# A change to a kernel

A Trainium2 kernel in Tile. Each change is traced through the code before it is run; then its result is given, and at the end why.

## The inputs

From the reference program:

~~~python
D_MODEL = 1024
BATCH = 1
SEQ = 256
DEPTH = 1
D_MIX = 2 * D_MODEL
D_SSD = D_MIX // 2
D_SC = D_MIX - D_SSD
SSD_HEADDIM = 64
SSD_HEADS = D_SSD // SSD_HEADDIM
SSD_GROUPS = 4
SSD_HPG = SSD_HEADS // SSD_GROUPS
SSD_STATE = 128
SSD_CONV = 4
D_XBC = D_SSD + 2 * SSD_GROUPS * SSD_STATE
CHUNK = 128
SC_GROUPS = 16
SC_CONV = 3
N_META = 16
META_PAD = CHUNK - N_META
IN_COLS = D_SSD + D_XBC + SSD_HEADS + 3 * D_SC
N_EXPERT_GROUPS = 4
EXPERTS_PER_GROUP = 4
N_EXPERTS = N_EXPERT_GROUPS * EXPERTS_PER_GROUP
TOP_K = 2
D_EXPERT = 512
EPS = 1e-6
kernel_name = "hymba_ssd_shortconv_hier_moe_block"
_drawn_inputs = setup_inputs
def setup_inputs(seed: int = 0) -> dict:
    key = jax.random.key(seed)
    ks = jax.random.split(key, 24)
    f32 = jnp.float32
    nrm = lambda k, shp, s: (jax.random.normal(k, shp, f32) * s)
    dt0 = jnp.exp(jax.random.uniform(ks[6], (DEPTH, SSD_HEADS), f32, np.log(1e-3), np.log(1e-1)))
    return {
        "x": jax.random.normal(ks[0], (BATCH, SEQ, D_MODEL), f32),
        "meta_tokens": nrm(ks[1], (N_META, D_MODEL), 1.0),
        "norm_mix": 1.0 + nrm(ks[2], (DEPTH, D_MODEL), 0.02),
        "w_in": nrm(ks[3], (DEPTH, D_MODEL, IN_COLS), D_MODEL ** -0.5),
        "ssd_conv_w": nrm(ks[4], (DEPTH, SSD_CONV, D_XBC), SSD_CONV ** -0.5),
        "ssd_conv_b": nrm(ks[5], (DEPTH, D_XBC), 0.02),
        "dt_bias": dt0 + jnp.log(-jnp.expm1(-dt0)),
        "A_log": jnp.log(jax.random.uniform(ks[7], (DEPTH, SSD_HEADS), f32, 1.0, 16.0)),
        "D_skip": 1.0 + nrm(ks[8], (DEPTH, SSD_HEADS), 0.1),
        "ssd_norm": 1.0 + nrm(ks[9], (DEPTH, D_SSD), 0.02),
        "sc_conv_w": nrm(ks[10], (DEPTH, SC_CONV, D_SC), SC_CONV ** -0.5),
        "sc_norm": 1.0 + nrm(ks[11], (DEPTH, D_SC), 0.02),
        "w_out": nrm(ks[12], (DEPTH, D_MIX, D_MODEL), D_MIX ** -0.5),
        "norm_ffn": 1.0 + nrm(ks[13], (DEPTH, D_MODEL), 0.02),
        "router_group_w": nrm(ks[14], (DEPTH, D_MODEL, N_EXPERT_GROUPS), D_MODEL ** -0.5),
        "router_group_b": nrm(ks[15], (DEPTH, N_EXPERT_GROUPS), 0.01),
        "router_expert_w": nrm(ks[16], (DEPTH, D_MODEL, N_EXPERTS), D_MODEL ** -0.5),
        "router_expert_b": nrm(ks[17], (DEPTH, N_EXPERTS), 0.01),
        "expert_w_gate": nrm(ks[18], (DEPTH, N_EXPERTS, D_MODEL, D_EXPERT), D_MODEL ** -0.5),
        "expert_w_up": nrm(ks[19], (DEPTH, N_EXPERTS, D_MODEL, D_EXPERT), D_MODEL ** -0.5),
        "expert_w_down": nrm(ks[20], (DEPTH, N_EXPERTS, D_EXPERT, D_MODEL), D_EXPERT ** -0.5),
        "norm_final": 1.0 + nrm(ks[21], (D_MODEL,), 0.02),
    }
def setup_inputs(seed=0):
    import zlib
    import numpy as np
    out = dict(_drawn_inputs(seed))
    spreads = {}
    factors = {'ssd_conv_b': 2.734,
     'ssd_norm': 2.791,
     'sc_norm': 4.348,
     'norm_ffn': 3.066,
     'router_group_b': 64.0,
     'router_expert_b': 6.744,
     'norm_final': 7.586}
    for name, (base, spread) in spreads.items():
        noise = np.random.default_rng([zlib.crc32(name.encode()), seed]).standard_normal(out[name].shape)
        drawn = base * np.exp(spread * noise) if base else spread * noise
        out[name] = __import__('jax').numpy.asarray(drawn.astype(out[name].dtype))
    for name, factor in factors.items():
        out[name] = (out[name] * factor).astype(out[name].dtype)
    return out
~~~

## The kernel

This version passes the check below. Parts that the changes do not touch are left out, as marked.

~~~python
import concourse.bass as bass
import concourse.tile as tile
from concourse import mybir
from concourse._compat import with_exitstack
from contextlib import ExitStack, nullcontext
F32 = mybir.dt.float32
F32R = mybir.dt.float32r
BF = mybir.dt.bfloat16
I32 = mybir.dt.int32
AF = mybir.ActivationFunctionType
OP = mybir.AluOpType
AX = mybir.AxisListType
PSUM = bass.MemoryType.PSUM
DRAM = bass.MemoryType.DRAM
L, NM, S, D = 272, 16, 256, 1024
# ... lines 16 to 22 stand in the diff
    return bass.AP(tensor=ap.tensor, offset=ap.offset + offset, ap=dims)
@with_exitstack
def body(ctx, tc, x, meta_tokens, norm_mix, w_in, ssd_conv_w, ssd_conv_b, dt_bias, A_log, D_skip,
         ssd_norm, sc_conv_w, sc_norm, w_out, norm_ffn, router_group_w, router_group_b,
# ... lines 27 to 29 left out
    V, A, G, T = nc.vector, nc.scalar, nc.gpsimd, nc.tensor
    ctx.enter_context(tc.manual_schedule())
    cp = ctx.enter_context(tc.tile_pool(name="consts", bufs=1))
    ps = ctx.enter_context(tc.tile_pool(name="psum", bufs=2, space=PSUM))
    dr = ctx.enter_context(tc.tile_pool(name="dram", bufs=1, space=DRAM))
    ring = ctx.enter_context(tc.tile_pool(name="ring", bufs=RING))
    def dump(name, ap):
        if dbg is not None and name in dbg:
            nc.sync.dma_start(dbg[name], ap)
    def slot(name, pool=None):
        return (pool or ring).tile([128, 2048], F32, name=name, tag="S")
    def bank(tag, name):
        return ps.tile([128, 512], F32, name=name, tag=tag, bufs=2)
    acc = [[ps.tile([128, 512], F32, name="acc%d%d" % (b, n), bufs=1) for n in range(2)] for b in range(2)]
    CH = [("B", 2048), ("C", 2560), ("xs0", 1024), ("xs1", 1536), ("z0", 0), ("z1", 512),
          ("c0", 4112), ("h0", 5136), ("b0", 3088), ("c1", 4624), ("h1", 5648), ("b1", 3600)]
    NIN = 2 * len(CH)
    NW = NIN + 8
    stream, home = {}, {}
    nload = [0, 0]
    def load(n, pool=None):
        for j in range(nload[0], min(nload[0] + n, NW + 96)):
            nload[0] += 1
            if pool is None:
                nload[1] += 1
            home[j] = pool
            w = slot("w%d" % j, pool)
            if j < NIN:
                w = w.rearrange("p (k c) -> p k c", k=KT)
                q = 2 if j == 0 else 1
                for i in range(q):
                    nc.sync.dma_start(w[:, :, i * (256 // q):(i + 1) * (256 // q)],
                                      raw(w_in, CH[j // 2][1] + 256 * (j % 2) + i * (256 // q),
                                          [[6160, 128], [128 * 6160, KT], [1, 256 // q]]))
            elif j < NW:
                w = w.rearrange("p (k c) -> p k c", k=2)
                nc.sync.dma_start(w, raw(w_out, (j - NIN) * 256 * D, [[D, 128], [128 * D, 2], [1, D]]))
            else:
                pair, r = divmod(j - NW, 12)
                kind, q = divmod(r, 4)
                src = (expert_w_gate, expert_w_up, expert_w_down)[kind]
                w = w.rearrange("p (s c) -> p s c", s=2)
                for c in range(0, 1024, 512 if j == NW + 95 else 1024):
                    n = 512 if j == NW + 95 else 1024
                    nc.sync.dma_start(w[:, :, c:c + n], raw(src, 2 * pair * D * 512 + 1024 * q + c,
                                                            [[4096, 128], [D * 512, 2], [1, n]]))
            stream[j] = w
    idt = cp.tile([128, 128], F32, name="idt")
    eps = cp.tile([128, 1], F32, name="eps")
    sl = cp.tile([128, CAP], F32, name="sl")
    gf = cp.tile([128, KT], F32, name="gf")
    rk = cp.tile([128, 2, NE], F32, name="rk")
    comb = cp.tile([128, 2, NE], F32, name="comb")
    G.iota(sl, pattern=[[1, CAP]], base=-1024, channel_multiplier=0, allow_small_or_imprecise_dtypes=True)
    fcol = cp.tile([128, KT], F32, name="fcol")
    lg = cp.tile([128, 2, 20], F32, name="lg")
    cnt = cp.tile([128, 2, 5, 4], F32, name="cnt")
    selg = cp.tile([128, 2, 4], F32, name="selg")
    eu = ExitStack()
    up = eu.enter_context(tc.tile_pool(name="upool", bufs=1, side="right"))
    es = ExitStack()
    bp = es.enter_context(tc.tile_pool(name="bconsts", bufs=1))
    wk = es.enter_context(tc.tile_pool(name="bwork", bufs=2))
    def small(name, cols=L):
        return wk.tile([128, L], F32, name=name, tag="s", bufs=3)[:, :cols]
    v = {}
    xt = slot("xt").rearrange("p (b d) -> p b d", b=2)
    sA = slot("sA")
    gmix, mt = sA[:, 0:1024], sA[:NM, 1024:2048]
    st = slot("sB")
    pr, jp, half, half2 = (st[:, 128 * i:128 * i + 128] for i in range(4))
    selr = st[:, 512:768].rearrange("p (a c) -> p a c", a=2)
    wdt = st[:, 768:896].rearrange("p (k c) -> p k c", k=KT)
    wdp = st[:, 1024:2048].rearrange("p (k c) -> p k c", k=KT)
    sC = slot("sC")
# ... lines 105 to 112 stand in the diff
    nc.sync.dma_start(xt[:, 1, :], raw(x, 128 * D, [[D, 128], [1, D]]))
    nc.sync.dma_start(wdt, raw(w_in, 3072, [[6160, 128], [128 * 6160, KT], [1, 16]]))
    load(1)
    dtb = bp.tile([16, 1], F32, name="dtb")
    nc.sync.dma_start(dtb, raw(dt_bias, 0, [[1, 16], [1, 1]]))
    row = lambda p, n: raw(p, 0, [[128, n], [1, 128]])
# ... lines 119 to 125 stand in the diff
    nc.sync.dma_start(dsk, raw(D_skip, 0, [[1, 2], [2, 8]]))
    nc.sync.dma_start(gf, raw(norm_ffn, 0, [[KT, 128], [1, KT]]))
    nc.sync.dma_start(fcol, raw(norm_final, 0, [[KT, 128], [1, KT]]))
    nc.sync.dma_start(wgr, raw(router_group_w, 0, [[4, 128], [512, KT], [1, 4]]))
    nc.sync.dma_start(wer, raw(router_expert_w, 0, [[16, 128], [2048, KT], [1, 16]]))
    rbias = bp.tile([128, 20], F32, name="rbias")
    nc.sync.dma_start(rbias[:, 0:4], raw(router_group_b, 0, [[0, 128], [1, 4]]))
    nc.sync.dma_start(rbias[:, 4:20], raw(router_expert_b, 0, [[0, 128], [1, 16]]))
    V.memset(eps, EPS)
    warm = bp.tile([128, 1], F32, name="warm")
    A.activation(warm, eps, AF.Sqrt)
    G.iota(jp, pattern=[[1, 128]], base=0, channel_multiplier=-1, allow_small_or_imprecise_dtypes=True)
    G.iota(half[:2], pattern=[[1, 128]], base=64, channel_multiplier=-64, allow_small_or_imprecise_dtypes=True)
    G.iota(mask[:, 0:256], pattern=[[1, 256]], base=16, channel_multiplier=-1, allow_small_or_imprecise_dtypes=True)
    G.iota(mask[:, 256:400], pattern=[[1, 144]], base=0, channel_multiplier=-1, allow_small_or_imprecise_dtypes=True)
    lowm = bp.tile([128, 4, 4], F32, name="lowm")
    G.iota(lowm, pattern=[[1, 4], [-1, 4]], base=0, channel_multiplier=0, allow_small_or_imprecise_dtypes=True)
# ... lines 143 to 151 stand in the diff
    V.memset(mean[:, 1], 0.0)
    V.memset(mean[0:64, 1, 0:16], 1.0 / 64)
    V.memset(mean[64:128, 1, 16:32], 1.0 / 64)
    V.tensor_scalar(idt, jp, 0.0, None, op0=OP.is_equal)
    V.tensor_scalar(upper, jp, 0.0, None, op0=OP.is_ge)
    V.tensor_scalar(nupper, jp, 0.0, -1.0, op0=OP.is_ge, op1=OP.mult)
    V.tensor_scalar(below, jp, 0.0, None, op0=OP.is_lt)
    sup = bp.tile([128, 128], BF, name="sup")
    V.tensor_scalar(sup, jp, 0.0, None, op0=OP.is_gt)
    uh = up.tile([128, KT, L], F32R, name="uh")
    ul = up.tile([128, KT, L], F32R, name="ul")
    rows_of = {0: (xt[:, 0], 128, NM), 1: (xt[:, 1], 128, NM + 128), 2: (mt, NM, 0)}
    un, rr = {}, {}
    un01 = slot("un")
# ... lines 166 to 174 stand in the diff
        src, rows, _ = rows_of[b]
        V.reciprocal(rr[b][:rows], rr[b][:rows])
        V.scalar_tensor_tensor(un[b][:rows], src, rr[b][:rows], gmix[:rows], op0=OP.mult, op1=OP.mult)
    def x_part(b):
        for n in range(2):
            T.matmul(acc[b][n], idt, xt[:, b, 512 * n:512 * (n + 1)], start=True, stop=False, skip_group_check=True)
    def u_turn(b):
        _, rows, t0 = rows_of[b]
        ps_ = []
        for q in range(2):
            p = bank(("pj", "m")[q], "up").rearrange("p (k t) -> p k t", k=4)[:, :, :rows]
            for i in range(4):
                k = 4 * q + i
                T.transpose(p[:, i], un[b][:rows, k * 128:(k + 1) * 128], idt[:rows, :rows])
            ps_.append(p)
        for q, p in enumerate(ps_):
            A.activation(uh[:, 4 * q:4 * q + 4, t0:t0 + rows], p, AF.Copy)
        return ps_
    def u_low(b, ps_):
        _, rows, t0 = rows_of[b]
        for q, p in enumerate(ps_):
            V.tensor_tensor(ul[:, 4 * q:4 * q + 4, t0:t0 + rows], p,
                            uh[:, 4 * q:4 * q + 4, t0:t0 + rows].bitcast(F32), op=OP.subtract)
# ... lines 198 to 201 left out
    NU = len(units)
    units += [("o", NIN + k // 2, k, 0) for k in range(16)]
    at = {(u[0], u[2]): i for i, u in enumerate(units)}
    parts = {}
    def split_hi(i):
        if i >= len(units) or i in parts:
# ... lines 208 to 213 left out
        f = slot("f%d" % i).bitcast(F32R)
        h, l = f[:, 0:1024], f[:, 1024:2048]
        if name != "o":
            h, l = (t.rearrange("p (k c) -> p k c", k=KT) for t in (h, l))
        A.activation(h, src, AF.Copy)
# ... lines 219 to 227 stand in the diff
        name, j, c, _ = units[i]
        src, h, l = parts[i][:3]
        (G if on_pool(name, c) else V).tensor_tensor(l, src, h.bitcast(F32), op=OP.subtract)
        if name == "o":
            yh, yl = parts[i][3:]
            V.tensor_tensor(yl, yt(c), yh.bitcast(F32), op=OP.subtract)
    def project(i):
        name, j, c, t0 = units[i]
        _, wh, wl = parts.pop(i)
        p = bank("pj", "p_%s_%d" % (name, c))[:, :L - t0]
        n = 0
        for st_, mv in ((wh, uh), (wh, ul), (wl, uh)):
            for k in range(KT):
                T.matmul(p, st_[:, k, :], mv[:, k, t0:], start=(n == 0), stop=(n == 3 * KT - 1))
                n += 1
        return p
    def out_product(i, b, ns=(0, 1)):
        wh, wl, yh, yl = parts[i][1:]
        for st_, mv in ((yh, wh), (yl, wh), (yh, wl)):
            for n in ns:
                T.matmul(acc[b][n], st_[:, 128 * b:128 * (b + 1)], mv[:, 512 * n:512 * (n + 1)],
                         start=False, stop=False, skip_group_check=True)
# ... lines 250 to 258 stand in the diff
        for b in range(2):
            T.transpose(tp[:, 16 * b:16 * b + 16], araw[:, 128 * b:128 * (b + 1)], idt[:16, :16])
        T.transpose(tp[:16, 32:48], araw[:, 256:272], idt[:16, :16])
# ... lines 262 to 264 left out
        V.scalar_tensor_tensor(ab, at_, -1.0, at_, op0=OP.mult, op1=OP.max)
        A.activation(ee, ab, AF.Exp, scale=-1.0)
    def dt_softplus(n):
        hp = ab
        if n == 0:
            V.tensor_scalar(s2, ee, 2.0, None, op0=OP.add)
            V.reciprocal(s2, s2)
            V.tensor_mul(s2, s2, ee)
            V.tensor_mul(zz, s2, s2)
            V.tensor_scalar(hp, zz, 1.0 / 17, None, op0=OP.mult)
        else:
# ... lines 276 to 287 stand in the diff
        T.matmul(kp[:, 32:48], nupper, dA[:, 1], start=True, stop=True)
        T.matmul(kp[:16, 48:64], nones, dA[:, 1], start=True, stop=False)
        T.matmul(kp[:16, 48:64], nupper[:16, :16], dA[:16, 2], start=False, stop=True)
        T.matmul(kp[:16, 256:368], dA[:, 0], upper[:, 16:128], start=True, stop=True)
        T.matmul(kp[:16, 368:496], dA[:, 1], upper, start=True, stop=True)
        T.matmul(kp[:16, 496:512], dA[:, 1], ones, start=True, stop=False)
        T.matmul(kp[:16, 496:512], dA[:16, 2], upper[:16, :16], start=False, stop=True)
        aT = wk.tile([128, 512], F32, name="r", tag="r")[:16, :S]
# ... lines 296 to 298 left out
        adr = dr.tile([16, S], F32, name="adr")
        nc.sync.dma_start(adr, aT)
        for a in range(2):
            v["abc", a] = slot("abc%d" % a).rearrange("p (h q) -> p h q", h=8)
            nc.sync.dma_start(v["abc", a], raw(adr, 8 * S * a, [[0, 128], [S, 8], [1, S]]))
        dump("dtt", dtt)
        dump("aT", aT)
    dcol = bp.tile([128, 8], F32, name="dcol")
    col = bp.tile([128, 128], F32, name="col")
    sel = bp.tile([128, 2, 128], F32R, name="sel")
    wr = bp.tile([128, KT, 32], F32, name="wr")
    four = bp.tile([128, 32], F32, name="four")
# ... lines 311 to 321 left out
        V.tensor_scalar(mask, mask, 0.0, None, op0=OP.is_ge)
    def columns2():
        V.tensor_scalar(half2[:2], half[:2], 64.0, None, op0=OP.is_ge)
        V.tensor_scalar(half[:2], half[:2], 128.0, None, op0=OP.is_lt)
# ... lines 326 to 330 left out
    def columns5():
        V.tensor_reduce(four, idt.rearrange("p (a c) -> p c a", a=4), axis=AX.X, op=OP.add)
        V.tensor_copy(selr[:, 0], four[:, 0:1].to_broadcast([128, 128]))
        V.tensor_copy(selr[:, 1, 0:64], four[:, 0:1].to_broadcast([128, 64]))
        V.tensor_copy(selr[:, 1, 64:128], four[:, 16:17].to_broadcast([128, 64]))
        V.tensor_copy(sel, selr)
    def columns3():
        V.tensor_tensor(wr[:, :, 0:4], wgr, gfr[:, :, None].to_broadcast([128, KT, 4]), op=OP.mult)
        V.tensor_tensor(wr[:, :, 4:20], wer, gfr[:, :, None].to_broadcast([128, KT, 16]), op=OP.mult)
        V.memset(wr[:, :, 20:32], 0.0)
        V.tensor_scalar(lowm, lowm, 0.0, 2e-38, op0=OP.is_le, op1=OP.mult)
    def xs_(t):
        return v["xs", t // 4][:, t % 4]
    def yt(t, n=1):
        y = v["y", t // 8]
        return y[:, t % 8] if n == 1 else y[:, t % 8:t % 8 + n]
    def cb_part(g):
        Ct, cbm = v["Ct"], v["cbm"]
        p = bank("m", "cbp")
        T.matmul(p[:, 0:256], Bt[:, g, 0:128], Ct[:, g], start=True, stop=True)
        T.matmul(p[:, 256:400], Bt[:, g, 128:256], Ct[:, g, 112:256], start=True, stop=True)
        T.matmul(p[:16, 400:416], Bt[:, g, 256:272], Ct[:, g, 240:256], start=True, stop=True)
# ... lines 353 to 358 stand in the diff
        T.transpose(p[:16, 2], xs_(t)[:, 256:272], idt)
        f = slice(128 * t, 128 * (t + 1))
        V.tensor_tensor(v["xdt"][:, 0:2, f].rearrange("p b (h d) -> p b h d", h=2),
                        p[:, 0:2].rearrange("p b (h d) -> p b h d", h=2),
                        dtt[:, 0:2, 2 * t:2 * t + 2][:, :, :, None].to_broadcast([128, 2, 2, 64]), op=OP.mult)
        V.tensor_tensor(v["xdt2"][:, f].rearrange("p (h d) -> p h d", h=2),
                        p[:16, 2].rearrange("p (h d) -> p h d", h=2),
                        dtt[:16, 2, 2 * t:2 * t + 2][:, :, None].to_broadcast([16, 2, 64]), op=OP.mult)
    def decay2():
        seg2 = v["seg2"]
        for a in range(2):
            V.tensor_tensor(seg2[:, 8 * a:8 * a + 8], v["abc", a][:16, :, 240:256],
                            kk[:16, 48 + 8 * a:56 + 8 * a][:, :, None].to_broadcast([16, 8, 16]), op=OP.add)
        V.tensor_scalar(seg2, seg2, 0.0, None, op0=OP.min)
        A.activation(seg2, seg2, AF.Exp)
    def decay(g):
        seg = v["seg", g % 2]
        for i in range(4):
            h = 4 * g + i
            a = v["abc", h // 8][:, h % 8]
            V.tensor_scalar(seg[:, i, 0:112], a[:, 0:112], kk[:, h:h + 1], 0.0, op0=OP.add, op1=OP.min)
            V.tensor_scalar(seg[:, i, 112:256], a[:, 112:256], kk[:, 16 + h:17 + h], 0.0, op0=OP.add, op1=OP.min)
            V.tensor_scalar(seg[:, i, 256:400], a[:, 112:256], kk[:, 32 + h:33 + h], 0.0, op0=OP.add, op1=OP.min)
    def decay_exp(g):
        A.activation(v["seg", g % 2], v["seg", g % 2], AF.Exp)
    def decay_cb(g):
        seg, seg2, cbm = v["seg", g % 2], v["seg2"], v["cbm"]
        V.tensor_tensor(seg, seg, cbm[:, g, 0:400][:, None, :].to_broadcast([128, 4, 400]), op=OP.mult)
        V.tensor_tensor(seg2[:, 4 * g:4 * g + 4], seg2[:, 4 * g:4 * g + 4],
                        cbm[:16, g, 400:416][:, None, :].to_broadcast([16, 4, 16]), op=OP.mult)
    def y_part(g):
        seg, seg2, xdt, xdt2 = v["seg", g % 2], v["seg2"], v["xdt"], v["xdt2"]
        yp = bank("m", "yp").rearrange("p (t q) -> p t q", t=2)
        for tt in range(2):
            t = 2 * g + tt
            for w in range(3):
                for hf in range(2):
# ... lines 396 to 401 left out
                    elif w == 1:
                        T.matmul(o[:, 112:256], xdt[:, 1, f], seg[:, i, 256:400], start=False, stop=False,
                                 tile_position=tpos)
                    else:
                        T.matmul(o[:, 240:256], xdt2[:, f], seg2[:, 4 * g + i], start=False, stop=True,
                                 tile_position=tpos)
# ... lines 408 to 418 left out
    def sums(key, t, n, kind):
        q = bank("m", "nq")[:, :S]
        for i in range(4):
            for a in range(n):
                T.matmul(q[32 * i:32 * i + 32], mean[:, kind], v["ysq", t // 8][:, t % 8 + n * i + a], start=(a == 0), stop=(a == n - 1),
                         tile_position=(0, 32 * i))
        r = small("nr", S)
        A.activation(r, q, AF.Sqrt, bias=eps)
# ... lines 427 to 429 left out
        V.tensor_tensor(rl, r, rh.bitcast(F32), op=OP.subtract)
        rr[key] = (rh, rl)
    def scaled(key, t, n, kind, i, gcol):
        q = bank("m", "nb")[:, :S]
        rows = slice(32 * i, 32 * i + 32)
# ... lines 435 to 481 left out
    B, C, X0, Z = at["B", 0], at["C", 0], at["xs0", 0], at["z0", 0]
# ... lines 483 to 496 left out
    before(Z + 1, 0, decay2)
    for g in range(4):
        s_ = Z + 1 + 3 * g
# ... lines 500 to 503 left out
    before(Z + 13, 0, z_silu)
    before(Z + 14, 0, y_gate, 0)
    before(Z + 15, 0, y_gate, 1)
    before(Z + 16, 0, squares, 0, 4)
    before(Z + 17, 0, squares, 4, 4)
    before(Z + 18, 0, sums, "ssd", 0, 2, 0)
    for i in range(4):
        before(Z + 20 + i, 0, scaled, "ssd", 0, 2, 0, i, gssd)
    before("c1", 2, sums, 0, 8, 1, 1)
    for i in range(4):
        before(at["h1", i], 0, scaled, 0, 8, 1, 1, i, gsc)
    before("o", 2, sums, 1, 12, 1, 1)
    for i in range(4):
        before("o", 4 + i, scaled, 1, 12, 1, 1, i, gsc[:, 4:8])
    END = len(units)
# ... lines 519 to 525 stand in the diff
    def hold(i):
        for first_, _, *a in HELD:
            if first_ == i and a:
                w = slot("h%d" % len(v))
                v[a[0]] = w if len(a) == 1 else w[:, 0:a[1] * a[2]].rearrange("p (a b) -> p a b", a=a[1])
        if i == C:
            v["Ct"] = v["CX"][:, 0:1024].rearrange("p (g t) -> p g t", g=4)
            v["xdt2"] = v["CX"][:16, 1024:2048]
# ... lines 534 to 539 stand in the diff
        load(max(0, min(left(k) for k in range(i + 1, END + 1)) - nload[1]))
    u_rstd(2)
    u_rstd(0)
# ... lines 543 to 598 left out
    ss = bp.tile([128, 2, 2], F32, name="ssh")
    rs = bp.tile([128, 2], F32, name="rsh")
# ... lines 601 to 612 left out
    def h_rstd(b):
# ... lines 614 to 616 left out
        A.activation(hh[:, b], hh[:, b], AF.Copy, scale=rs[:, b:b + 1])
    def logits(b, q):
        if q == 0:
            lp[b] = bank("pj", "lp")
        for i in range(4):
            T.matmul(lp[b][32 * i:32 * i + 32, 0:128], wr[:, 4 * q + i], hT[b, q][:, 128 * i:128 * i + 128],
                     start=(q == 0), stop=(q == 1), tile_position=(0, 32 * i))
# ... lines 624 to 626 left out
    def logits_sum(b):
        T.matmul(rp[:, 32 * b:32 * b + 32], part[b], four, start=True, stop=True)
        V.scalar_tensor_tensor(lg[:, b], rp[:, 32 * b:32 * b + 20], rs[:, b:b + 1], rbias, op0=OP.mult, op1=OP.add)
    def places(b):
        l5 = lg[:, b].rearrange("p (s i) -> p s i", i=4)
        gt = small("gt", 80).rearrange("p (s i j) -> p s i j", i=4, j=4)
        V.tensor_tensor(gt, l5[:, :, None, :].to_broadcast([128, 5, 4, 4]),
                        l5[:, :, :, None].to_broadcast([128, 5, 4, 4]), op=OP.subtract)
        V.tensor_tensor(gt, gt, lowm[:, None].to_broadcast([128, 5, 4, 4]), op=OP.is_ge)
        V.tensor_reduce(cnt[:, b], gt, axis=AX.X, op=OP.add)
        V.scalar_tensor_tensor(mem[:, b].rearrange("p (g i) -> p g i", g=4), cnt[:, b, 1:5], 1.5,
                               cnt[:, b, 0][:, :, None].to_broadcast([128, 4, 4]), op0=OP.is_lt, op1=OP.is_gt)
    def ranks(b):
        p = rp[:, 64 + 16 * b:80 + 16 * b]
        T.matmul(p, sup, mem[:, b], start=True, stop=(b == 0))
        if b:
            T.matmul(p, onesb, mem[:, 0], start=False, stop=True)
        V.scalar_tensor_tensor(rk[:, b], mem[:, b], -1024.0, p, op0=OP.mult, op1=OP.add)
# ... lines 645 to 681 stand in the diff
            T.matmul(wp[:, 0:128], idt, idt, start=True, stop=True)
    for i in last:
        out_product(i, 0)
# ... lines 685 to 692 left out
    for i in last[:2]:
        out_product(i, 1, (1,))
        load(1)
    for q in range(2):
        logits(0, q)
    logits_part(0)
# ... lines 699 to 705 stand in the diff
    wp = bank("m", "wp")
    busy(2)
    h_turn(1, 1)
    ranks(0)
# ... lines 710 to 721 stand in the diff
    pick(P, 0, 1)
    for b in range(2):
        T.matmul(rp[0:1, 96:112], onesb[:, 0:1], mem[:, b], start=(b == 0), stop=(b == 1))
    most = cp.tile([1, 1], F32, name="most")
# ... lines 726 to 731 stand in the diff
    dump("hh", hh)
    def refill(n):
# ... lines 734 to 751 stand in the diff
            T.matmul(o[64 * s:64 * s + 64], X[:, 128 * k + 64 * s:128 * k + 64 * s + 64], w[:, s, c],
                     start=first_, stop=last_, tile_position=(0, 64 * s))
    def turned(hb):
        hbk = hb.rearrange("p (m k) -> p k m", k=4)
# ... lines 756 to 762 stand in the diff
        Yh = wk.tile([128, 512], F32R, name="Yh", tag="Yh")
        Yl = wk.tile([128, 512], F32R, name="Yl", tag="Yl")
        A.activation(Yh, y, AF.Copy, scale=ws)
        V.scalar_tensor_tensor(Yl, y, ws, Yh.bitcast(F32), op0=OP.mult, op1=OP.subtract)
        return Yh, Yl
    def scatter(b, n, PT, Y, stop=False):
        for part in Y:
            T.matmul(acc[b][n], PT[:, 128 * b:128 * (b + 1)], part, start=False,
                     stop=stop and part is Y[-1], skip_group_check=True)
    def fin_part(q):
        p = bank("pj", "fp")
        for i in range(4):
            T.matmul(p[:, 128 * i:128 * i + 128], on1, dg[:, 4 * q + i], start=True, stop=True)
        V.tensor_copy(fin.rearrange("p (m k) -> p k m", k=KT)[:, 4 * q:4 * q + 4],
# ... lines 777 to 786 stand in the diff
    rem = [wk.tile([128, 512], F32R, name="rem", tag=t).bitcast(BF) for t in ("Yh", "Yl")]
    for b in range(2):
        A.activation(hparts[0][b], hh[:, b], AF.Copy)
        V.tensor_tensor(hh[:, b], hh[:, b], hparts[0][b], op=OP.subtract)
        A.activation(hparts[1][b], hh[:, b], AF.Copy)
        V.tensor_tensor(rem[b], hh[:, b], hparts[1][b], op=OP.subtract)
    for b in range(2):
        A.activation(hparts[2][b], rem[b], AF.Copy)
    def gather3(P, X, q):
        p = bank("pj", "xp").rearrange("p (k t) -> p k t", k=4)
        for i in range(4):
            for j in range(3):
# ... lines 799 to 806 stand in the diff
        for i in range(n):
            free.append(home[done[0]])
            done[0] += 1
        refill(n)
    def over():
        with tc.For_i(0, NE // 2, 1) as iv:
            w = []
            for kind, src in enumerate((expert_w_gate, expert_w_up, expert_w_down)):
                for q in range(4):
                    wt = slot("over%d%d" % (kind, q), free[len(w)]).rearrange("p (s c) -> p s c", s=2)
                    for e in range(2):
                        a = src[0, bass.ds(iv * 2 + e, 1)].rearrange("e a b -> (e a b)").rearrange("(p m) -> p m", p=128)
# ... lines 819 to 838 stand in the diff
                    for k in range(KT):
                        half_product(g, Xo.rearrange("p k t -> p (k t)"), w[4 * kind + k // 2], k,
                                     slice(k % 2 * 512, k % 2 * 512 + 512), k == 0, k == KT - 1)
                    if kind == 0:
                        A.activation(hbo, g, AF.Silu)
                    else:
                        V.tensor_mul(hbo, hbo, g)
                hdo = turned(hbo)
                for n in range(2):
                    y = bank("m", "yd")
                    for k in range(4):
                        half_product(y, hdo, w[8 + k], k, slice(512 * n, 512 * n + 512), k == 0, k == 3)
                    Y = weighed(y, wso, n)
                    for b in range(2):
# ... lines 853 to 860 stand in the diff
        last = pair == 7
        Xf = X.rearrange("p k t -> p (k t)")
        for kind in range(2):
            g = bank("pj", "gu")
            for k in range(KT):
                half_product(g, Xf, w_of(pair, kind, k // 2), k, slice(k % 2 * 512, k % 2 * 512 + 512), k == 0,
                             k == KT - 1)
                if k % 2:
                    used(1)
# ... lines 870 to 904 stand in the diff
        ys = [bank("m", "yd") for n in range(2)]
        for k in range(4):
            w = w_of(pair, 2, k)
            for n in range(2):
                half_product(ys[n], hd, w, k, slice(512 * n, 512 * n + 512), k == 0, k == 3)
            used(1)
        if last:
            break
        Y = weighed(ys[0], ws, 0)
        def rest(PT=PT, ws=ws, y=ys[1], Y=Y):
            for b in range(2):
                scatter(b, 0, PT, Y)
            return weighed(y, ws, 1)
        keep = []
# ... lines 919 to 925 stand in the diff
        scatter(b, 0, PT, Y[:1])
    for b in range(2):
        scatter(b, 0, PT, Y[1:], True)
        scatter(b, 1, PT.bitcast(F32), [Y1], True)
    def norm_part(b, c0, w):
        c = slice(c0, c0 + w)
        V.scalar_tensor_tensor(oo[:, b, c], acc[b][c0 // 512][:, c0 % 512:c0 % 512 + w], s3[:, b:b + 1], fin[:, c],
                               op0=OP.mult, op1=OP.mult)
        (nc.sync, A)[c0 // 512].dma_start(raw(out, b * 128 * D + c0, [[D, 128], [1, w]]), oo[:, b, c])
    def squares_of(b, n):
        A.activation(oo[:, b, 512 * n:512 * n + 512], acc[b][n], AF.Square, accum_out=s4[:, b, n:n + 1])
    def root(b):
        A.activation(s3[:, b:b + 1], s4[:, b, 1:2], AF.Sqrt, bias=s4[:, b, 0:1], scale=1.0 / D)
    def first_sum(b):
        V.tensor_scalar(s4[:, b, 0:1], s4[:, b, 0:1], 1.0 / D, EPS, op0=OP.mult, op1=OP.add)
# ... lines 941 to 944 left out
    V.reciprocal(s3[:, 0:1], s3[:, 0:1])
# ... lines 946 to 952 left out
    V.reciprocal(s3[:, 1:2], s3[:, 1:2])
# ... lines 954 to 973 left out
~~~

## The check

Each version is built for the chip and then run in the instruction-level simulator with its race detector on. The run must end, and the outputs must be finite and agree with the reference within bounds. A version can fail by a data race, a semaphore race, a deadlock, NaN or inf, wrong values, a read of memory that it has not written, or a refusal by the build. The simulator fills memory that was never written with NaN and refuses most reads of bytes that still belong to an earlier tile. Tile gives a tile its slot at its first write; tiles of one tag take their slots in the order in which the code first writes them, while other ready work may be reordered; a deadlock over slots is found when the kernel is built. The race detector takes semaphore waits and drains, with what follows from them, as order. Queue order serves between TensorE's matmuls and transposes, except in the row-tile case below; on another engine it does not order a compute instruction's write after an earlier compute instruction's read, whatever the distance. It also counts as data races, when nothing orders them, two engines on one PSUM bank and 32-partition quadrant, reads included; two matmuls from different row tiles of one tiling mode into one bank and quadrant; and two Pool instructions in which different Q7 cores both read or both write the same 16 partitions, the cores being counted from each operand's start partition. A wait on an engine's compute instruction covers its earlier compute instructions. Most reads of SBUF or PSUM bytes last written under another tensor's name are refused, padding included.

## Change 1, to the kernel above

~~~diff
--- before.py
+++ after.py
@@ -16,7 +16,7 @@
 KT = 8
 NE, CAP = 16, 64
 EPS = 1e-6
-RING, RING2 = 21, 2
+RING, RING2 = 21, 3
 def on_pool(name, c):
     return name not in ("o", "dt") and c % 2 == (name != "c1")
 def raw(ap, offset, dims):
@@ -105,8 +105,8 @@
     Bt = sC[:, 0:1088].rearrange("p (g t) -> p g t", g=4)
     mask = sC[:, 1088:1488]
     upper, nupper, below = (sC[:, 1488 + 128 * i:1616 + 128 * i] for i in range(3))
-    wgr = bp.tile([128, KT, 4], F32, name="wgr")
-    wer = bp.tile([128, KT, 16], F32, name="wer")
+    wer = st[:, 896:1024].rearrange("p (k c) -> p k c", k=KT)
+    wgr = sC[:, 1872:1904].rearrange("p (k c) -> p k c", k=KT)
     nc.sync.dma_start(mt, meta_tokens)
     nc.sync.dma_start(xt[:, 0, :], raw(x, 0, [[D, 128], [1, D]]))
     nc.sync.dma_start(gmix, raw(norm_mix, 0, [[0, 128], [1, D]]))
@@ -119,7 +119,8 @@
     for p, a, n in ((ssd_conv_b, 0, 16), (ssd_conv_w, 16, 64), (sc_conv_w, 80, 24), (ssd_norm, 104, 8),
                     (sc_norm, 112, 8), (norm_ffn, 120, 8)):
         nc.sync.dma_start(pr[a:a + n, :], row(p, n))
-    alog = bp.tile([128, 16], F32, name="alog")
+    alog, ea, ones, nones = (sC[:, 1904 + 16 * i:1920 + 16 * i] for i in range(4))
+    norms = bp.tile([128, 6], F32, name="norms")
     nc.sync.dma_start(alog, raw(A_log, 0, [[0, 128], [1, 16]]))
     load(5)
     dsk = bp.tile([2, 8], F32, name="dsk")
@@ -143,9 +144,7 @@
     G.memset(wdp, 0.0)
     onesb = bp.tile([128, 128], BF, name="onesb")
     V.memset(onesb, 1.0)
-    ones = bp.tile([128, 16], F32, name="ones")
     V.memset(ones, 1.0)
-    nones = bp.tile([128, 16], F32, name="nones")
     V.memset(nones, -1.0)
     mean = bp.tile([128, 2, 32], F32, name="mean")
     V.memset(mean[:, 0], 1.0 / 256)
@@ -166,9 +165,9 @@
     def u_rstd(b):
         src, rows, _ = rows_of[b]
         un[b] = mt if b == 2 else un01[:, 1024 * b:1024 * b + 1024]
-        ss = bp.tile([128, 1], F32, name="ss%d" % b)
+        ss = norms[:, b:b + 1]
         A.activation((un01[:, 1024:2048] if b == 2 else un[b])[:rows], src, AF.Square, accum_out=ss[:rows])
-        r = bp.tile([128, 1], F32, name="rs%d" % b)
+        r = norms[:, 3 + b:4 + b]
         A.activation(r[:rows], ss[:rows], AF.Sqrt, bias=eps[:rows], scale=1.0 / D)
         rr[b] = r
     def u_scale(b):
@@ -219,9 +218,8 @@
         parts[i] = [src, h, l]
         if name == "o":
             yh = wk.tile([128, S], F32R, name="yh", tag="yh", bufs=3)
-            yl = wk.tile([128, S], F32R, name="yl", tag="yl", bufs=3)
             A.activation(yh, yt(c), AF.Copy)
-            parts[i] += [yh, yl]
+            parts[i] += [yh, yt(c).bitcast(F32R)]
     def split_lo(i):
         if i >= len(units):
             return
@@ -250,9 +248,6 @@
     araw = sA[:16, 0:L]
     tm = sA[:, 288:528]
     at_, ab, ee, s2, zz = (tm[:, 48 * i:48 * i + 48] for i in range(5))
-    ea = bp.tile([128, 16], F32, name="ea")
-    dtt = bp.tile([128, 3, 16], F32, name="dtt")
-    dA = bp.tile([128, 3, 16], F32, name="dA")
     kk = bp.tile([128, 64], F32, name="kk")
     def dt_turn():
         tp = bank("m", "tp")
@@ -276,12 +271,13 @@
             for c in ((15, 13, 11, 9), (7, 5, 3))[n - 1]:
                 V.scalar_tensor_tensor(hp, hp, 1.0 / c, zz, op0=OP.add, op1=OP.mult)
     def dt_last():
-        hp = ab
+        hp, dtt, dA = ab, v["dtt"], v["dA"]
         V.scalar_tensor_tensor(hp, hp, 1.0, s2, op0=OP.add, op1=OP.mult)
         V.tensor_scalar(at_, at_, 0.0, None, op0=OP.max)
         V.scalar_tensor_tensor(dtt.rearrange("p b h -> p (b h)"), hp, 2.0, at_, op0=OP.mult, op1=OP.add)
         V.scalar_tensor_tensor(dA, dtt, -1.0, ea[:, None, :].to_broadcast([128, 3, 16]), op0=OP.mult, op1=OP.mult)
     def dt_sums():
+        dtt, dA = v["dtt"], v["dA"]
         kp = bank("m", "kp")
         T.matmul(kp[:, 0:16], nupper, dA[:, 0], start=True, stop=True)
         T.matmul(kp[:, 16:32], below, dA[:, 0], start=True, stop=True)
@@ -353,6 +349,7 @@
         V.tensor_mul(cbm[:, g, 0:400], p[:, 0:400], mask)
         V.tensor_mul(cbm[:16, g, 400:416], p[:16, 400:416], upper[:16, :16])
     def xdt_part(t):
+        dtt = v["dtt"]
         p = bank("m", "xT").rearrange("p (b f) -> p b f", b=4)
         for b in range(2):
             T.transpose(p[:, b], xs_(t)[:, 128 * b:128 * (b + 1)], idt)
@@ -519,7 +516,7 @@
     HELD = [(0, 0), (0, C + 4), (0, X0 + 3), (0, C + 6), (C, Z + 13, "CX"), (C + 3, Z + 13, "CB"), (C + 3, Z + 4),
             (C + 3, Z + 10), (X0, Z + 7, ("xs", 0), 4, L), (X0 + 4, Z + 13, ("xs", 1), 4, L),
             (X0 + 3, Z + 13, "xdt", 2, D), (Z, Z + 15, "zs", 8, S), (Z + 4, at["o", 7], ("y", 0), 8, S),
-            (at["h0", 0], at["o", 15], ("y", 1), 8, S), (Z + 1, Z + 13, ("seg", 0), 4, 400),
+            (at["h0", 0], END, ("y", 1), 8, S), (Z + 1, Z + 13, ("seg", 0), 4, 400),
             (Z + 1, Z + 13, ("seg", 1), 4, 400), (Z + 16, Z + 18, ("ysq", 0), 8, S),
             (at["b0", 0], at["o", 2], ("ysq", 1), 8, S), (at["c0", 0], at["b0", 0], "cc0", 4, 258),
             (at["c1", 0], at["b1", 0], "cc1", 4, 258), (END, END)] + 3 * [(0, END)] + [(0, at["h1", 0]), (0, 0)]
@@ -534,6 +531,8 @@
         if i == C + 3:
             v["cbm"] = v["CB"][:, 0:1664].rearrange("p (g q) -> p g q", g=4)
             v["seg2"] = v["CB"][:16, 1664:1920].rearrange("p (h q) -> p h q", h=16)
+            v["dtt"], v["dA"] = (v["CB"][:, 1920 + 48 * a:1968 + 48 * a].rearrange("p (b h) -> p b h", b=3)
+                                 for a in range(2))
     def fill(i):
         used = lambda k: min((k + 1) // 2, NW)
         left = lambda k: RING - sum(h[0] <= k <= h[1] for h in HELD) + used(k)
@@ -645,37 +644,13 @@
     def pick(P, pair, b):
         V.tensor_tensor(P[:, b], sl[:, None].to_broadcast([128, 2, CAP]),
                         rk[:, b, 2 * pair:2 * pair + 2][:, :, None].to_broadcast([128, 2, CAP]), op=OP.is_equal)
-    def weights(pool):
-        l10 = lg.rearrange("p b (s i) -> p (b s) i", i=4)
-        mx = pool.tile([128, 10], F32, name="mx")
-        V.tensor_reduce(mx, l10, axis=AX.X, op=OP.max)
-        ex = pool.tile([128, 10, 4], F32, name="ex")
-        V.tensor_tensor(ex, l10, mx[:, :, None].to_broadcast([128, 10, 4]), op=OP.subtract)
-        A.activation(ex, ex, AF.Exp)
-        top = pool.tile([128, 2, 5, 4], F32, name="top")
-        V.tensor_scalar(top, cnt, 1.5, None, op0=OP.is_lt)
-        V.memset(top[:, :, 0], 1.0)
-        V.tensor_tensor(ex, ex, top.rearrange("p b s i -> p (b s) i"), op=OP.mult)
-        den = pool.tile([128, 2, 5], F32, name="den")
-        V.tensor_reduce(den.rearrange("p b s -> p (b s)"), ex, axis=AX.X, op=OP.add)
-        V.reciprocal(den, den)
-        V.tensor_tensor(ex, ex, den.rearrange("p b s -> p (b s)")[:, :, None].to_broadcast([128, 10, 4]),
-                        op=OP.mult)
-        V.tensor_scalar(selg, cnt[:, :, 0], 0.5, None, op0=OP.is_lt)
-        for b in range(2):
-            V.tensor_tensor(selg[:, b], selg[:, b], den[:, b, 0:1].to_broadcast([128, 4]), op=OP.mult)
-            V.tensor_tensor(comb[:, b].rearrange("p (g i) -> p g i", g=4), ex[:, 5 * b + 1:5 * b + 5],
-                            selg[:, b][:, :, None].to_broadcast([128, 4, 4]), op=OP.mult)
-    def gather(P, X, q, tag="m", b_=(0, 1), p=None):
+    def gather(P, q, tag="m", b_=(0, 1), p=None):
         if p is None:
             p = bank(tag, "xp").rearrange("p (k t) -> p k t", k=4)
         for b in b_:
             for i in range(4):
                 T.matmul(p[:, i], hh[:, b].rearrange("p (m k) -> p k m", k=KT)[:, 4 * q + i],
                          P[:, b].rearrange("p s c -> p (s c)"), start=(b == 0 and i == 0), stop=(b == 1), skip_group_check=True)
-        if 1 in b_:
-            V.tensor_tensor(X[:, 4 * q:4 * q + 4], p, gf[:, 4 * q:4 * q + 4][:, :, None].to_broadcast([128, 4, 128]),
-                            op=OP.mult)
         return p
     def busy(n):
         for i in range(n):
@@ -699,7 +674,7 @@
     h_turn(1, 0)
     logits_sum(0)
     out_product(last[2], 1, (1,))
-    load(1)
+    load(2)
     h_copy(1, 1)
     places(0)
     logits(1, 0)
@@ -710,12 +685,12 @@
     busy(3)
     logits(1, 1)
     busy(2)
-    P = cp.tile([128, 2, 2, CAP], F32, name="P", bufs=2)
+    P = wk.tile([128, S], F32, name="P", tag="yh", bufs=3).rearrange("p (b s c) -> p b s c", b=2, s=2)
     pick(P, 0, 0)
     logits_part(1)
     h_rstd(1)
     logits_sum(1)
-    xp = [gather(P, None, q, ("m", "pj")[q], (0,)) for q in range(2)]
+    xp = [gather(P, q, ("m", "pj")[q], (0,)) for q in range(2)]
     places(1)
     ranks(1)
     busy(0)
@@ -726,6 +701,8 @@
     mosti = cp.tile([1, 1], I32, name="mosti")
     V.tensor_reduce(most, rp[0:1, 96:112], axis=AX.X, op=OP.max)
     V.tensor_copy(mosti, most)
+    for q in range(2):
+        gather(P, q, None, (1,), xp[q])
     es.close()
     wk = ctx.enter_context(tc.tile_pool(name="dwork", bufs=1, reuse_waits="tile"))
     free = []
@@ -734,18 +711,45 @@
         for i in range(n):
             if nload[0] < NW + 96:
                 load(1, free.pop(0))
+    def weights():
+        l10 = lg.rearrange("p b (s i) -> p (b s) i", i=4)
+        tm = wk.tile([128, S], F32, name="tm", tag="PT")
+        mx, den = tm[:, 0:10], tm[:, 10:20].rearrange("p (b s) -> p b s", b=2)
+        ex = tm[:, 20:60].rearrange("p (s i) -> p s i", i=4)
+        top = tm[:, 60:100].rearrange("p (b s i) -> p b s i", b=2, i=4)
+        V.tensor_reduce(mx, l10, axis=AX.X, op=OP.max)
+        V.tensor_tensor(ex, l10, mx[:, :, None].to_broadcast([128, 10, 4]), op=OP.subtract)
+        A.activation(ex, ex, AF.Exp)
+        V.tensor_scalar(top, cnt, 1.5, None, op0=OP.is_lt)
+        V.memset(top[:, :, 0], 1.0)
+        V.tensor_tensor(ex, ex, top.rearrange("p b s i -> p (b s) i"), op=OP.mult)
+        V.tensor_reduce(den.rearrange("p b s -> p (b s)"), ex, axis=AX.X, op=OP.add)
+        V.reciprocal(den, den)
+        V.tensor_tensor(ex, ex, den.rearrange("p b s -> p (b s)")[:, :, None].to_broadcast([128, 10, 4]),
+                        op=OP.mult)
+        V.tensor_scalar(selg, cnt[:, :, 0], 0.5, None, op0=OP.is_lt)
+        for b in range(2):
+            V.tensor_tensor(selg[:, b], selg[:, b], den[:, b, 0:1].to_broadcast([128, 4]), op=OP.mult)
+            V.tensor_tensor(comb[:, b].rearrange("p (g i) -> p g i", g=4), ex[:, 5 * b + 1:5 * b + 5],
+                            selg[:, b][:, :, None].to_broadcast([128, 4, 4]), op=OP.mult)
+        for i in range(3):
+            V.tensor_copy(cparts[:, :, :, i], comb)
+            if i < 2:
+                V.tensor_tensor(comb, comb, cparts[:, :, :, i], op=OP.subtract)
+    cparts = wk.tile([128, 2, NE, 3], BF, name="cparts")
+    idb = idt.bitcast(BF).rearrange("p (c h) -> p c h", h=2)[:, :, 1]
     def back(P, cm):
         p = bank("m", "ptp")
         for b in range(2):
-            T.transpose(p[:, 128 * b:128 * (b + 1)], P[:, b].rearrange("p s c -> p (s c)"), idt)
+            T.matmul(p[:, 128 * b:128 * (b + 1)], P[:, b].rearrange("p s c -> p (s c)"), idb, start=True, stop=True)
         for s in range(2):
             for b in range(2):
-                T.matmul(p[64 * s:64 * s + 64, 256:257], P[:, b, s], cm[:, b, s:s + 1],
-                         start=(b == 0), stop=(b == 1), tile_position=(0, 64 * s))
-        PT = wk.tile([128, S], F32R, name="PT")
+                T.matmul(p[64 * s:64 * s + 64, 256:259], P[:, b, s], cm[:, b, s], start=(b == 0), stop=(b == 1),
+                         tile_position=(0, 64 * s))
+        PT = wk.tile([128, S], F32R, name="PT", tag="PT")
         ws = wk.tile([128, 1], F32, name="ws")
         A.activation(PT, p[:, 0:256], AF.Copy)
-        V.tensor_copy(ws, p[:, 256:257])
+        V.tensor_reduce(ws, p[:, 256:259], axis=AX.X, op=OP.add)
         return PT, ws
     def half_product(o, X, w, k, c, first_, last_):
         for s in range(2):
@@ -756,7 +760,7 @@
         p = bank("m", "hbp")
         for k in range(4):
             T.transpose(p[:, 128 * k:128 * (k + 1)], hbk[:, k], idt)
-        hd = wk.tile([128, 512], F32, name="hd")
+        hd = wk.tile([128, 512], F32, name="hd", tag="Yl")
         V.tensor_copy(hd, p)
         return hd
     def weighed(y, ws, n):
@@ -777,10 +781,16 @@
                       p.rearrange("p (k m) -> p k m", k=4))
     def w_of(pair, kind, q):
         return stream[NW + 12 * pair + 4 * kind + q]
+    def rows(X, p, q):
+        V.tensor_tensor(X[:, 4 * q:4 * q + 4], p, gf[:, 4 * q:4 * q + 4][:, :, None].to_broadcast([128, 4, 128]),
+                        op=OP.mult)
     X = wk.tile([128, KT, 128], F32, name="X")
     for q in range(2):
-        gather(P, X, q, None, (1,), xp[q])
-    weights(wk)
+        rows(X, xp[q], q)
+    weights()
+    P = wk.tile([128, 2, 2, CAP], BF, name="P", bufs=2)
+    for b in range(2):
+        pick(P, 0, b)
     h3 = wk.tile([128, 2, D], BF, name="h3")
     hb0, hb1 = (hh[:, b].bitcast(BF).rearrange("p (j d) -> p j d", j=2) for b in range(2))
     hparts = [[h3[:, 0], hb0[:, 0]], [h3[:, 1], hb0[:, 1]], [hb1[:, 0], hb1[:, 1]]]
@@ -799,8 +809,7 @@
                 for b in range(2):
                     T.matmul(p[:, i], hparts[j][b].rearrange("p (m k) -> p k m", k=KT)[:, 4 * q + i],
                              P[:, b].rearrange("p s c -> p (s c)"), start=(j == b == 0), stop=(j == 2 and b == 1))
-        V.tensor_tensor(X[:, 4 * q:4 * q + 4], p, gf[:, 4 * q:4 * q + 4][:, :, None].to_broadcast([128, 4, 128]),
-                        op=OP.mult)
+        rows(X, p, q)
     dump("comb", comb)
     done = [NW]
     def used(n):
@@ -819,20 +828,18 @@
                         nc.sync.dma_start(wt[:, e], a[:, 1024 * q:1024 * q + 1024])
                     w.append(wt)
             wo = slot("overh", free[12])
-            hbo, Po = wo[:, 0:512], wo[:, 512:768].rearrange("p (b s c) -> p b s c", b=2, s=2)
-            rkd = wk.tile([128, 2, 2], F32, name="rkd")
+            hbo, Po = wo[:, 0:512], wo[:, 512:640].bitcast(BF).rearrange("p (b s c) -> p b s c", b=2, s=2)
+            rkd = wo[:, 648:652].rearrange("p (b s) -> p b s", b=2)
             V.tensor_copy(rkd, rk[:, :, bass.ds(iv * 2, 2)])
-            cmd = wk.tile([128, 2, 2], F32, name="cmd")
-            V.tensor_copy(cmd, comb[:, :, bass.ds(iv * 2, 2)])
+            cmd = wo[:, 640:646].bitcast(BF).rearrange("p (b s i) -> p b s i", b=2, s=2)
+            V.tensor_copy(cmd, cparts[:, :, bass.ds(iv * 2, 2)])
             for r in range(1, S // CAP):
                 V.tensor_scalar(rkd, rkd, float(CAP), None, op0=OP.subtract)
-                Pbo = wk.tile([128, 2, 2, CAP], BF, name="Pb")
-                for t in (Po, Pbo):
-                    V.tensor_tensor(t, sl[:, None, None].to_broadcast([128, 2, 2, CAP]),
-                                    rkd[:, :, :, None].to_broadcast([128, 2, 2, CAP]), op=OP.is_equal)
+                V.tensor_tensor(Po, sl[:, None, None].to_broadcast([128, 2, 2, CAP]),
+                                rkd[:, :, :, None].to_broadcast([128, 2, 2, CAP]), op=OP.is_equal)
                 Xo = wk.tile([128, KT, 128], F32, name="X")
                 for q in range(2):
-                    gather3(Pbo, Xo, q)
+                    gather3(Po, Xo, q)
                 PTo, wso = back(Po, cmd)
                 for kind in range(2):
                     g = bank("pj", "gu")
@@ -853,8 +860,6 @@
                         scatter(b, n, PTo, Y)
     rv = nc.values_load(mosti, min_val=0, max_val=S)
     left = {}
-    on1 = wk.tile([128, 128], F32, name="on1")
-    V.memset(on1, 1.0)
     s3 = wk.tile([128, 2], F32, name="s3")
     s4 = wk.tile([128, 2, 2], F32, name="s4")
     for pair in range(8):
@@ -870,35 +875,35 @@
                 for f in left.pop((kind, k), []):
                     f()
             if kind == 0:
-                hb = wk.tile([128, 512], F32, name="hb", tag="hb")
+                hb = wk.tile([128, 512], F32, name="hb", tag="Yh")
                 A.activation(hb, g, AF.Silu)
                 if last:
                     ff = slot("fin", free.pop(0))
                     dg, fin = ff[:, 0:1024].rearrange("p (k m) -> p k m", k=KT), ff[:, 1024:2048]
                     oo = slot("o", free.pop(0)).rearrange("p (b d) -> p b d", b=2)
+                    on1 = oo[:, 0, 0:128]
+                    V.memset(on1, 1.0)
                     V.tensor_tensor(dg, idt[:, None].to_broadcast([128, KT, 128]),
                                     fcol[:, :, None].to_broadcast([128, KT, 128]), op=OP.mult)
                 if not last:
-                    Pn = cp.tile([128, 2, 2, CAP], F32, name="P", bufs=2)
-                    Pb = wk.tile([128, 2, 2, CAP], BF, name="Pb")
+                    Pn = wk.tile([128, 2, 2, CAP], BF, name="P", bufs=2)
                     for b in range(2):
                         pick(Pn, pair + 1, b)
-                        pick(Pb, pair + 1, b)
             else:
                 V.tensor_mul(hb, hb, g)
         if last:
             with tc.If(rv > CAP):
                 over()
             A.activation(s3[:, 0:1], eps, AF.Sqrt)
-        PT, ws = back(P, comb[:, :, 2 * pair:2 * pair + 2])
+        PT, ws = back(P, cparts[:, :, 2 * pair:2 * pair + 2])
         if not last:
             X = wk.tile([128, KT, 128], F32, name="X")
-            gather3(Pb, X, 0)
+            gather3(Pn, X, 0)
         else:
             fin_part(0)
         hd = turned(hb)
         if not last:
-            gather3(Pb, X, 1)
+            gather3(Pn, X, 1)
             P = Pn
         else:
             fin_part(1)
@@ -919,7 +924,7 @@
         left[0, 1] = [lambda f=rest, k=keep: k.append(f())]
         left[0, 3] = [lambda b=b, PT=PT, k=keep: scatter(b, 1, PT, k[0]) for b in range(2)]
     Y = weighed(ys[0], ws, 0)
-    Y1 = wk.tile([128, 512], F32, name="Y1", tag="hb")
+    Y1 = wk.tile([128, 512], F32, name="Y1", tag="Yh")
     A.activation(Y1[:, 0:256], ys[1][:, 0:256], AF.Copy, scale=ws)
     V.tensor_scalar(Y1[:, 256:512], ys[1][:, 256:512], ws, None, op0=OP.mult)
     for b in range(2):
~~~

### Trace

1. The hunks, in order.
   - `RING2` goes from 2 to 3.
   - `wer` and `wgr` move from `bp` into `st[:, 896:1024]` and `sC[:, 1872:1904]`.
   - `alog, ea, ones, nones` move into `sC[:, 1904:1968]`; `norms` replaces six one-column tiles.
   - `yl` is dropped; the low part is written over `yt(c)`, and `("y", 1)` is held to `END`.
   - `dtt` and `dA` move into `CB` columns 1920 to 2016.
   - `gather` loses its evacuation, `weights` moves later, and one `load(1)` becomes `load(2)`.
   - The first `P` takes tag "yh"; its second gather half runs before `es.close()`.
   - `cparts` (three bf16 parts of `comb`) and `idb` (a bf16 view of `idt`) feed `back`.
   - `hd` takes tag "Yl"; `hb` and `Y1` take "Yh"; `tm` takes "PT".
   - Later `P` is bf16 and `Pb` goes; `over` keeps `Po`, `cmd`, `rkd` inside `wo`; `on1` moves into `oo`.

2. Columns of `st`: `pr`, `jp`, `half`, `half2` fill 0:512, `selr` 512:768, `wdt` 768:896, `wer` 896:1024, `wdp` 1024:2048. `KT`*16 = 128 fits exactly. Columns of `sC`: `Bt` 0:1088, `mask` 1088:1488, three triangles 1488:1872, `wgr` 1872:1904 (8*4 = 32), then four 16-wide pieces to 1968. No overlap, and all lie below 2048.

3. Do those slots live long enough? `columns3` reads `wgr` and `wer`, and `ones` is last read in `dt_sums`. The `HELD` list keeps three slots from 0 to C+4, X0+3 and C+6, and others later. Where `columns3` is called lies in left-out lines. `selr`, in the same `st`, is read by `columns5`, and `mask`, in `sC`, by `cb_part`; the hold of `sC` must therefore outlast `cb_part`. The printed lines give no later read of `wer` than `columns3`.

4. `norms` columns: `ss` takes b and `r` takes 3+b, b in 0..2, so 0..5 in a six-column tile. `accum_out=ss[:rows]` writes before the Sqrt reads. For b=2 only 16 rows are written and read. Closed.

5. `yl` over `yt(c)`. `A.activation(yh, yt(c), AF.Copy)` reads first; `V.tensor_tensor(yl, yt(c), yh.bitcast(F32), op=OP.subtract)` then writes in place, element onto the same element. `yl` is `yt(c).bitcast(F32R)`, and the matmul reads it as F32R after an F32R-typed write. Does anything read `yt(c)` afterwards as y? The norm work ends before its c is split, since `split_hi` copies the finished y. Lifetimes: `("y", 0)` is held to `at["o", 7]`, and `("y", 1)` now to `END`. `out_product` for c in 0..7 reads `yl` from `("y", 0)`. An `out_product` issued after the next occupant's load would still be ordered by Tile: a slot is released after all accessors. But accessors coded later than the new tile's first write would keep that new tile waiting for its slot. `out_product(i, 0)` and `out_product(i, 1, ...)` for `last` run after `END`; `last` is used as `last[:2]` and `last[2]`, so three units at least, c = 13 to 15, in `("y", 1)`. The slot change to `END` answers that. For c=7, its product lags its split by only a few units, since "yh" has `bufs=3`; unit c's `yh` must be consumed before c+3's. The matching lag for `yl` past `at["o", 7]` is decided by the left-out main loop.

6. A check on that hold: `left(k) = RING - sum(h[0] <= k <= h[1])`, so `("y", 0)` is counted through `at["o", 7]`. `fill(i)` takes the minimum over k from i+1, so at i = `at["o", 7]` the freed slot may be loaded. Slots of one tag rotate by release; the new tile's first write is a DMA waiting on release of the old tile. If `out_product` of c=7 is coded at unit 7 before `fill`, all is in order. Split runs ahead of the product, so the read at product 7 is the last one.

7. `dtt` and `dA` in `CB`: `seg2` ends at 1920, then 1920:1968 and 1968:2016. `v["dtt"]` is set in `hold(C + 3)`. `dt_last` reads `v["dtt"]` and must run after it. The hold of `CB` runs C+3 to Z+13. `dtt`'s last reader is `xdt_part`, before `y_part`. `dt_sums` and `dt_last` are scheduled in left-out lines 483 to 496; `sC`'s `ones` and `sA`'s `at_` bound them. A KeyError would be a builder failure; the printed lines do not decide it. The partition use `dA[:16, 2]` is the same as earlier. `dump("dtt", dtt)` finds its local name.

8. The first `P`: `wk.tile([128, S], F32, tag="yh", bufs=3)`, 256 columns, the shape of `yh`. Earlier `yh` tiles are F32R of the same size. Its slot needs release of the tile three earlier. With c = 13, 14, 15 in `last`, the new tile takes the slot of c=13's `yh`. At `pick(P, 0, 0)`, which products remain? `out_product(last[2], 1, (1,))` is coded before it, and so are `last[:2]`. All `yh` reads precede. No cycle.

9. `gather(P, q, None, (1,), xp[q])` uses the banks given by `xp`. Between the halves `ranks(1)` uses `rp`, and `xp[0]` holds a bank of tag "m", `xp[1]` one of "pj". The evacuation `rows(X, xp[q], q)` comes later, with `bank("m", ...)` not called between. `hh` is still fp32 there, because its splitting into `hparts` is coded after. `pick(P, 0, 1)` is printed before. Closed.

10. `weights()` writes `cparts`, allocated after the `def` but before the call. Parts: bf16 copy, then the difference, three times; the sum carries 24 bits. `comb` becomes a residue; does a later reader want whole `comb`? `back(P, cparts[...])` and `cmd` both use `cparts`; only `dump("comb", comb)`, a debug output, remains. `tm` shares tag "PT" with F32R `PT`, both 1 KiB; `tm`'s last read comes before the first `back`. The strided `cparts[:, :, :, i]` write in bf16 is to SBUF, which is legal.

11. `idb` takes index 1 of each bf16 pair, the high half of the fp32 word: 1.0 = 0x3F800000 gives 0x3F80 = bf16 1.0. `T.matmul(p[128 cols], P[:, b] , idb, start=True, stop=True)` gives P transposed: contraction over tokens, output rows (s c). Both operands bf16, output fp32. Legal. Two starts in one bank: the second clears the first's bits but not its data, and nothing accumulates there. For columns 256:259, b=0 starts and b=1 adds; s=0 writes partitions 0:64 and s=1 64:128, different quadrants, so bits do not cross. `tile_position=(0, 64*s)` with 64 stationary columns fits. The reduce over three columns gives `ws`. Is the reduced axis X on PSUM legal? VectorE can read PSUM, and this reduce has only one input there.

12. Tags: `hb` on "Yh" and `hd` on "Yl", `wk` with `bufs=1`. Per pair, code order: `hb` is first written at kind 0. From the second pair on, the prior "Yh" tile is the previous pair's. `Y = weighed(ys[0], ws, 0)` writes `Yh0`, `Yl0`; `rest`, in `left[0, 1]`, scatters Y and then calls `weighed(y, ws, 1)`, giving `Yh1`, `Yl1`; `left[0, 3]` scatters those. These callbacks run inside kind 0's k loop, before `hb`. So "Yh" goes: Yh0, Yh1, hb, Yh0. `hb`'s last read is `turned`, before `weighed`. "Yl" goes: Yl0, Yl1, hd, Yl0; `hd`'s last read is the k=3 product before `weighed`. In `weighed` both tiles are first written after `ys` finishes. No cycle.

13. Last pair: `hb` sits in "Yh" when `over()` runs, and `over` calls `weighed`, which allocates `Yh`. `hb` is written at kind 0 and multiplied at kind 1; `over()` is coded after both kinds but before `hd = turned(hb)`. So inside `over` a new `Yh` with tag "Yh" and `bufs=1` needs the slot of `hb`, whose last accessor, `turned(hb)`, is coded after `over`. Does the left-out code change `hb`? The printed lines: `hb = wk.tile([128, 512], F32, name="hb", tag="Yh")`, then `if last: with tc.If(rv > CAP): over()`, then `hd = turned(hb)`. Nothing copies `hb` aside.

14. What follows? The slot's release depends on `turned`'s transposes, which the queue places behind the `If` block; the `Yh` write in the block waits on that release. Before the change `hb` had its own tag "hb", and no tile of `over` used it. A static build sees the cycle whether or not `rv > CAP`. `hd` on "Yl" is only written later, and `PT` is allocated after `over`, so those cause none.

15. Remaining: `wo` pieces are `hbo` 0:512, `Po` 512:640 as 256 bf16, `cmd` 640:646 as 12 bf16, `rkd` 648:652; disjoint. `on1` in `oo[:, 0, 0:128]` is read by `fin_part`, before `squares_of` writes `oo`. Both fit.

16. Forecast: the certain fault is `hb` in the one "Yh" slot, live across `over`, whose `weighed` needs that slot. Slots of one tag follow code order, so the new `Yh` waits on a release by `turned(hb)`, which stands behind the `If`. The build should find that deadlock. The unseen schedule of `columns3` and `dt_last` ranks below it.

Verdict before the run: it deadlocks (chance of passing: 7 in 100).

### Result

The version deadlocked.

~~~text
DeadlockException: Deadlock detected!
Tile Yh_4085 (needed by I-3915, BassTileConditionalBlock from kernel.py::895) is waiting for a slot of tag 'Yh' (without tag= or offset=, a tile's tag is its name) of pool 'dwork' (bufs=1); all of that tag's slots are held by hb_3891.
If the tiles on a line above must be live at the same time, raise bufs= for their tag or give some of them another tag.
  line 975, in kernel: with tile.TileContext(nc) as tc:
~~~

## Trying a fix

Step 13 found it: `Yh_4085`, inside the `If`, needs the one "Yh" slot held by `hb_3891`. The same slip recurs: `over`'s first `Yl` needs the slot of `hdo` before n=1; `Y1`, on "Yh", has to wait for `scatter`. Room in live `oo` and reordered products cost no new tile.

~~~diff
--- before.py
+++ after.py
@@ -852,9 +852,10 @@
                         V.tensor_mul(hbo, hbo, g)
                 hdo = turned(hbo)
+                yo = [bank("m", "yd") for n in range(2)]
                 for n in range(2):
-                    y = bank("m", "yd")
                     for k in range(4):
-                        half_product(y, hdo, w[8 + k], k, slice(512 * n, 512 * n + 512), k == 0, k == 3)
-                    Y = weighed(y, wso, n)
+                        half_product(yo[n], hdo, w[8 + k], k, slice(512 * n, 512 * n + 512), k == 0, k == 3)
+                for n in range(2):
+                    Y = weighed(yo[n], wso, n)
                     for b in range(2):
                         scatter(b, n, PTo, Y)
@@ -876,10 +877,13 @@
                     f()
             if kind == 0:
-                hb = wk.tile([128, 512], F32, name="hb", tag="Yh")
-                A.activation(hb, g, AF.Silu)
                 if last:
                     ff = slot("fin", free.pop(0))
                     dg, fin = ff[:, 0:1024].rearrange("p (k m) -> p k m", k=KT), ff[:, 1024:2048]
                     oo = slot("o", free.pop(0)).rearrange("p (b d) -> p b d", b=2)
+                    hb = oo[:, 1, 0:512]
+                else:
+                    hb = wk.tile([128, 512], F32, name="hb", tag="Yh")
+                A.activation(hb, g, AF.Silu)
+                if last:
                     on1 = oo[:, 0, 0:128]
                     V.memset(on1, 1.0)
@@ -925,5 +929,5 @@
         left[0, 3] = [lambda b=b, PT=PT, k=keep: scatter(b, 1, PT, k[0]) for b in range(2)]
     Y = weighed(ys[0], ws, 0)
-    Y1 = wk.tile([128, 512], F32, name="Y1", tag="Yh")
+    Y1 = oo[:, 1, 512:1024]
     A.activation(Y1[:, 0:256], ys[1][:, 0:256], AF.Copy, scale=ws)
     V.tensor_scalar(Y1[:, 256:512], ys[1][:, 256:512], ws, None, op0=OP.mult)
~~~

The last `hb` and `Y1` take disjoint columns of `oo`, apart from `on1`, and are read before `squares_of` writes there. In `over` all reads of `hdo` now precede the first `Yl`, as in the pair loop; two "m" banks suffice. No pool grows. The risk is left-out code, such as the early schedule of `dt_last` or `columns3`, and `oo` living across the `If`; the build reached `over`, which favours a pass. Chance of passing: 77 in 100.

The patched version was refused by the build.

~~~text
DOES NOT COMPILE: [INTERNAL_ERROR] [NCC_INLA001] Unhandled exception with message: === BIR verification failed ===
Reason: Instruction output is consumed by FP32r matmult I-2202 but is not rounded to FP32r
Instruction: I-1123
Opcode: TensorScalarPtr
Instruction Source: (TensorScalarPtr: I-1123)Source Kernel "kernel:"File "kernel.py",line 407
Output index: 0
Argument AP:
Access Pattern: [[2048,128],[1,256]]
Offset: 0
Memory Location: {h16_1107}@SB<0,34432>(128x8192)#Internal DebugInfo: <h16_1107||[128, 2048]>
[cut]
~~~

### A second try, on top of the first

The first try's deadlock is gone and slot allocation now succeeds; a fault that it hid shows in the chip build. I-1123, a TensorScalarPtr of line 407, writes 256 fp32 columns at offset 0 of slot `h16_1107`; FP32r matmul I-2202 consumes them, unrounded. The text is cut after the location. The change's `yt(c).bitcast(F32R)` likely causes it: the slot is first written with y in fp32, then overwritten by `yl` in F32R. The refusal evidently still counts the earlier write. A repair can stop reading that slot as FP32r. Restoring three `yl` tiles would spend the space saved. Keeping `yl` in place as F32 and viewing `wh` as F32 in its product needs none, as with `Y1` and `PT.bitcast(F32)`.

~~~diff
--- before.py
+++ after.py
@@ -220,5 +220,5 @@
             yh = wk.tile([128, S], F32R, name="yh", tag="yh", bufs=3)
             A.activation(yh, yt(c), AF.Copy)
-            parts[i] += [yh, yt(c).bitcast(F32R)]
+            parts[i] += [yh, yt(c)]
     def split_lo(i):
         if i >= len(units):
@@ -242,5 +242,5 @@
     def out_product(i, b, ns=(0, 1)):
         wh, wl, yh, yl = parts[i][1:]
-        for st_, mv in ((yh, wh), (yl, wh), (yh, wl)):
+        for st_, mv in ((yh, wh), (yl, wh.bitcast(F32)), (yh, wl)):
             for n in ns:
                 T.matmul(acc[b][n], st_[:, 128 * b:128 * (b + 1)], mv[:, 512 * n:512 * (n + 1)],
~~~

No FP32r matmul reads the y slots through `yl` any more; both operands of that product are F32, which asks for no rounding, and `x_part` already adds F32 products into the same accumulators. Values can only gain precision. Slots and space are unchanged. The remaining risk is a further refusal or a race that this message, which is cut, still hides; the patch itself brings little. Chance of passing: 82 in 100.

The patched version passed the check.

The run confirms that both faults are cured for the check (the patched version was not run on a chip). That line 407, which is left out, writes y is a guess. "`x_part` already adds F32 products" is loosely put: its F32 products open the sums, with `start=True`. Given up is F32R in the product of `yl` and `wh`; a separate F32R tile for `yl` was the other place. The `hdo` and `Y1` hunks had no run of their own.

## Why change 1 failed

The rule for the deadlock comes from the message and from Tile: with bufs=1 a slot frees only after every accessor of its tile, and an `If` is scheduled as one unit, whatever `rv` holds. Before change 1 `hb` had the tag "hb", shared only with `Y1`, and no tile of `over` used it.

The rule for the second fault comes from the refusal: a tile that an FP32r matmul consumes needs the arithmetic instructions that write it, like the TensorScalarPtr here, to round to FP32r, and a later overwrite that rounds did not satisfy it. Before the change the separate `yl` tile, written in F32R, met it. The patched version meets it by reading the y slots only as F32 in that product.

On a chip. The build stops while the instructions are being ordered, so no program exists and nothing reaches a chip.

The trace in hindsight. Step 13 decided the first fault: `hb` outlives `over` in the one "Yh" slot.

Step 5 missed the second. It took the F32R-typed write of `yl` over `yt(c)` as enough for an F32R read; the build refused that slot for a write that was not rounded.

Step 14 is false in "`hd` on "Yl" is only written later": `over` runs `hdo = turned(hbo)`, a "Yl" tile read again by the n=1 products, after the n=0 `weighed` needs a "Yl" slot. That is likely another cycle, not run alone.

Step 12's list omits `Y1`, on "Yh", written before `scatter(b, 0, PT, Y[:1])` reads the `Yh` holding that slot; those matmuls read nothing of `Y1`, so it only waits for them. The patched version has neither.

Three slips changed nothing: step 14 calls "hb" the own tag of `hb`, but `Y1` shared it; it also puts `PT` after `over`, but `back` makes one inside `over` too; and step 10 counts three differences, but `if i < 2` takes two.

Steps 3, 5, 7 and 8 left points of order to lines not printed. The pass shows that no fault that the check finds lay there, but not the order itself; step 8's c = 13, 14, 15 stays a guess.

To carry over. When tiles are merged onto one tag with bufs=1, list every first write and last read of that tag in code order, including those in functions called from an `If` block. Where the written order is fixed, as by `manual_schedule` here, a tile read after the block must not hold a slot that the block needs. When a tile is dropped by writing over another and an FP32r matmul reads that other tile, check also that every arithmetic instruction that writes that tile rounds to FP32r.
